# A change to a kernel

A Trainium2 kernel in raw Bass. Each change is traced through the code before it is run; then its result is given, and at the end why.

## The inputs

From the reference program:

~~~python
D_MODEL = 1024
BATCH = 1
SEQ = 2048
DEPTH = 1
DEC_BATCH = 1
DEC_SEQ = 64
PAST_LEN = 256
CHUNK = 64
N_META = 16
HEAD_DIM = 64
SWA_HEADS = 8
SWA_KV_HEADS = 2
SWA_GROUP = SWA_HEADS // SWA_KV_HEADS
WINDOW = 128
WINDOW_CHUNKS = WINDOW // CHUNK
DIFF_HEADS = 4
DIFF_V_DIM = 2 * HEAD_DIM
SWA_Q_W = SWA_HEADS * HEAD_DIM
SWA_KV_W = SWA_KV_HEADS * HEAD_DIM
DIFF_QK_W = DIFF_HEADS * 2 * HEAD_DIM
DIFF_V_W = DIFF_HEADS * DIFF_V_DIM
PROJ_W = SWA_Q_W + 2 * SWA_KV_W + 2 * DIFF_QK_W + DIFF_V_W
MIX_W = SWA_Q_W + DIFF_V_W
D_FF = -(-8 * D_MODEL // (3 * 256)) * 256
ROPE_THETA = 10000.0
NORM_EPS = 1e-6
Q_BLOCK = 128
ATTN_SCALE = HEAD_DIM ** -0.5
kernel_name = 'hymba_swa_sink_diff_attn_stream_step'
_drawn_inputs = setup_inputs
def setup_inputs(seed: int = 0) -> dict:
    key = jax.random.key(seed)
    ks = jax.random.split(key, 24)
    nrm = jax.random.normal
    f32 = jnp.float32
    swa_rows = min(WINDOW, PAST_LEN)
    return {
        'x_prompt': nrm(ks[0], (BATCH, SEQ, D_MODEL), f32),
        'x_sample': nrm(ks[1], (DEC_BATCH, DEC_SEQ, D_MODEL), f32),
        'cache_swa_k': nrm(ks[2], (DEPTH, DEC_BATCH, N_META + swa_rows, SWA_KV_HEADS, HEAD_DIM), f32),
        'cache_swa_v': nrm(ks[3], (DEPTH, DEC_BATCH, N_META + swa_rows, SWA_KV_HEADS, HEAD_DIM), f32),
        'cache_diff_k': nrm(ks[4], (DEPTH, DEC_BATCH, N_META + PAST_LEN, DIFF_HEADS, 2, HEAD_DIM), f32),
        'cache_diff_v': nrm(ks[5], (DEPTH, DEC_BATCH, N_META + PAST_LEN, DIFF_HEADS, DIFF_V_DIM), f32),
        'meta_tokens': nrm(ks[6], (N_META, D_MODEL), f32),
        'norm_mix_g': 1.0 + 0.02 * nrm(ks[7], (DEPTH, D_MODEL), f32),
        'w_in': nrm(ks[8], (DEPTH, D_MODEL, PROJ_W), f32) * D_MODEL ** -0.5,
        'attn_sinks': 0.5 * nrm(ks[9], (DEPTH, SWA_HEADS), f32),
        'lambda_q1': 0.1 * nrm(ks[10], (DEPTH, HEAD_DIM), f32),
        'lambda_k1': 0.1 * nrm(ks[11], (DEPTH, HEAD_DIM), f32),
        'lambda_q2': 0.1 * nrm(ks[12], (DEPTH, HEAD_DIM), f32),
        'lambda_k2': 0.1 * nrm(ks[13], (DEPTH, HEAD_DIM), f32),
        'subln_g': 1.0 + 0.02 * nrm(ks[14], (DEPTH, DIFF_V_DIM), f32),
        'w_out': nrm(ks[15], (DEPTH, MIX_W, D_MODEL), f32) * MIX_W ** -0.5,
        'norm_ffn_g': 1.0 + 0.02 * nrm(ks[16], (DEPTH, D_MODEL), f32),
        'w_gate': nrm(ks[17], (DEPTH, D_MODEL, D_FF), f32) * D_MODEL ** -0.5,
        'w_up': nrm(ks[18], (DEPTH, D_MODEL, D_FF), f32) * D_MODEL ** -0.5,
        'w_down': nrm(ks[19], (DEPTH, D_FF, D_MODEL), f32) * D_FF ** -0.5,
        'final_norm_g': 1.0 + 0.02 * nrm(ks[20], (D_MODEL,), f32),
    }
def setup_inputs(seed=0):
    import zlib
    import numpy as np
    out = dict(_drawn_inputs(seed))
    spreads = {}
    factors = {'attn_sinks': 26.12,
     'lambda_q1': 8.0,
     'subln_g': 5.259,
     'norm_ffn_g': 4.312,
     'final_norm_g': 8.667}
    for name, (base, spread) in spreads.items():
        noise = np.random.default_rng([zlib.crc32(name.encode()), seed]).standard_normal(out[name].shape)
        drawn = base * np.exp(spread * noise) if base else spread * noise
        out[name] = __import__('jax').numpy.asarray(drawn.astype(out[name].dtype))
    for name, factor in factors.items():
        out[name] = (out[name] * factor).astype(out[name].dtype)
    return out
~~~

## The kernel

This version passes the check below. Parts that the changes do not touch are left out, as marked.

~~~python
import math
from contextlib import ExitStack
import numpy as np
import concourse.bass as bass
from concourse import mybir
f32 = mybir.dt.float32
f16 = mybir.dt.float16
bf16 = mybir.dt.bfloat16
i32 = mybir.dt.int32
ACT = mybir.ActivationFunctionType
ALU = mybir.AluOpType
AX = mybir.AxisListType
RMAX = bass.bass_isa.ReduceOp.max
P = 128
D = 1024
KC = D // P
SEQ = 2048
# ... lines 18 to 21 left out
HS = 8
KVS = 2
GRP = HS // KVS
HDIF = 4
HC = 2 * HDIF
# ... lines 27 to 32 left out
NT = SEQ // P
TS = NT
NTT = NT + 1
C_QA, C_KA, C_VA, C_QD, C_KD, C_VD = 0, 512, 640, 768, 1280, 1792
NQ = HS + HC
# ... lines 38 to 40 left out
NKT = NT + 4
# ... lines 42 to 158 left out
def phase_project(g, WH, WL, K1, VH, VL, MW):
    nc, dram = g.nc, g.dram
    with ExitStack() as ctx:
# ... lines 162 to 167 left out
        KN = g.sb("k_split", [P, HC, P], f16, ctx)
# ... lines 169 to 172 left out
        QO = g.sb("qT_hi_hi", [P, HS, P], f16, ctx)
        QT = [g.ps(f"qT_ps{n}", [P, HS * P], f16, ctx) for n in range(2)]
# ... lines 175 to 177 left out
        KT = g.ps("kT_ps", [P, HC * P], f16, ctx)
# ... lines 179 to 196 left out
        with nc.Block() as block:
            @block.sync
            def _(sp):
# ... lines 200 to 209 left out
                def store(i, last):
# ... lines 211 to 219 left out
                    m = slice(DEC, DEC + META)
# ... lines 221 to 231 left out
                def store_q1(i):
                    row, *n = (reg(x) for x in (i * P, 2 * i + 3, 2 * i + 4))
                    for part in range(2):
                        sp.wait_ge(qt_out, n[part])
                        sp.sem_inc(sp_turns, 1)
                        sp.dma_start(g.q1[bass.ds(row, P), HS * P * part:HS * P * (part + 1)],
# ... lines 238 to 240 left out
                def load_cached():
                    sp.wait_ge(lo_ok, NTT)
                    sp.wait_ge(scanned, 3 * NT)
                    for n, (at, rows) in enumerate(((0, P), (P, P), (2 * P, META))):
                        for name, a, b in (("cache_diff_k", 0, HC * HD), ("cache_diff_v", HC * HD, D)):
# ... lines 246 to 278 left out
                sp.wait_ge(stored, STORES * NT + 16 * (9 + n))
# ... lines 280 to 304 left out
            def _(dve):
# ... lines 306 to 336 left out
                def q_lo(i, part, first):
# ... lines 338 to 340 left out
                    h = slice(HS * part, HS * part + HS)
                    c = (C_QA, C_QD)[part]
                    nc.vector.scalar_tensor_tensor(QL[:, h, :], Z[:, c:c + HS * HD].rearrange("p (h d) -> p h d", d=HD), col(S_A),
# ... lines 344 to 378 left out
                for n in range(3):
                    dve.wait_ge(cache_in[n], 32)
                    dve.wait_ge(kt_ok, NTT + n)
                    split_lo(NTT + n, cached[n][:, 0:HC * HD], cached[n][:, HC * HD:D])
            @block.scalar
            def _(act):
# ... lines 385 to 409 left out
                def q_hi(i, part, first):
# ... lines 411 to 415 left out
                    nc.scalar.activation(QH[:, HS * part:HS * part + HS, :].rearrange("p h (r d) -> p h r d", r=2),
                                         Z[:, c:c + HS * HD].rearrange("p (h d) -> p h d", d=HD).unsqueeze(2)
                                         .broadcast_to([P, HS, 2, HD]), ACT.Copy, scale=col(S_A)).then_inc(qh_ok, 1)
                def qT_out(i, part):
                    act.wait_ge(qt_ok, 2 * i + part + 1)
                    act.wait_ge(q1_stored, 16 * (2 * i + part) + 16)
                    nc.scalar.activation(QO[:, :, :], QT[part][:, :].rearrange("p (h n) -> p h n", h=HS),
                                         ACT.Copy).then_inc(qt_out, 1)
                def kT_out(i):
                    act.wait_ge(kt_ok, i + 1)
                    nc.scalar.activation(K1[:, :, bass.ds(i * P, P)], KT[:, :].rearrange("p (h n) -> p h n", h=HC),
# ... lines 427 to 456 left out
                kT_out(NT)
                for part in range(2):
                    qT_out(NT, part)
                for n in range(3):
# ... lines 461 to 463 left out
                    split_hi(NTT + n, cached[n][:, 0:HC * HD], cached[n][:, HC * HD:D])
                    kT_out(NTT + n)
            @block.tensor
            def _(pe):
# ... lines 468 to 477 left out
                def k_transposes(i):
                    pe.wait_ge(kv_lo, i + 1)
                    pe.wait_ge(kt_out, i + 1)
                    for h in range(HC):
                        last = nc.tensor.transpose(KT[:, h * P:(h + 1) * P], KN[:, h, :], g.ident[:, :])
                    last.then_inc(kt_ok, 1)
                def q_transposes(i):
                    for part in range(2):
                        pe.wait_ge(qh_ok, 2 * i + part + 1)
                        pe.wait_ge(qt_out, 2 * i + part + 1)
                        for h in range(HS):
                            last = nc.tensor.transpose(QT[part][:, h * P:(h + 1) * P], QH[:, HS * part + h, :], g.ident[:, :])
                        last.then_inc(qt_ok, 1)
                def product(i, b, k, first):
# ... lines 492 to 498 left out
                    c = slice(384 * k, 384 * (k + 1))
# ... lines 500 to 519 left out
                k_transposes(NT)
                q_transposes(NT)
                for n in range(1, 4):
                    k_transposes(NT + n)
# ... lines 524 to 526 left out
    before = {0: {0: 1, 1: 1, 2: 2}, 1: {0: 2, 1: 3, 2: 3}}[b][w]
    return ((i - b) // 2) * 3 + before
def row_tiles(eng, body):
    body(0, 0, True, False)
    with eng.Fori(1, NT - 1, 2) as i:
        body(i, 1, False, False)
        body(i + 1, 0, False, False)
    body(NT - 1, 1, False, False)
    body(NT, 0, False, True)
def phase_window(g):
    nc, dram = g.nc, g.dram
    with ExitStack() as ctx:
        NW = NT + 4
        W_S, W_CW, W_CM = NT + 1, NT + 2, NT + 3
# ... lines 541 to 546 left out
        QL = g.sb("wq_lo_max", [P, HS, HD + 2], f16, ctx)
        Q1 = [g.sb(f"wqT_hi_hi{n}", [P, HS, P], f16, ctx) for n in range(2)]
        Q2 = [g.sb(f"wqT_lo_max{n}", [HD + 2, HS, P], f16, ctx) for n in range(2)]
# ... lines 550 to 552 left out
        SINK = g.sb("sinks", [P, HS], f32, ctx)
        MX = g.sb("wrow_max", [P, HS], f32, ctx)
        MU = g.sb("wrow_max_used", [P, 3, HS], f32, ctx)
        SX = [g.sb(f"wsink_exps{n}", [P, 2, HS], f32, ctx) for n in range(2)]
        DN = g.sb("wden", [P, 4, GRP], f32, ctx)
        AO = [g.sb(f"wout{n}", [P, HS * HD], f32, ctx) for n in range(2)]
        TQ = g.ps("wqT_ps", [P, HS * P], f16, ctx)
        MP = [g.ps(f"wmax_ps{n}", [P, 512], f32, ctx) for n in range(2)]
        SP = [g.ps(f"ws_ps{n}", [P, 512], f32, ctx) for n in range(3)]
# ... lines 562 to 565 left out
        q_in = [s("q_in0"), s("q_in1")]
# ... lines 567 to 583 left out
        with nc.Block() as block:
            @block.sync
            def _(sp):
                sp.dma_start(KR[:, 1:NT + 2, :], g.scr[:, :].rearrange("(t p) c -> p t c", p=P)).then_inc(kv_in, 16)
                sp.dma_start(SINK[:, :], dram["attn_sinks"].broadcast_to([P, HS])).then_inc(kv_in, 16)
# ... lines 589 to 593 left out
                def load(i, b):
# ... lines 595 to 599 left out
                    sp.dma_start(Q1[b][:, :, :].rearrange("p h n -> p (h n)"), g.q1[bass.ds(row, P), 0:HS * P]).then_inc(q_in[b], 16)
# ... lines 601 to 603 left out
                    sp.dma_start(QL[:, :, 0:HD], g.ql[bass.ds(row, P), 0:HS * HD].rearrange("p (h d) -> p h d", d=HD))\
                        .then_inc(q_in[b], 16)
                load(0, 0)
                def store(i, b):
                    row = i * P if isinstance(i, int) else sp.snap(i * P)
                    sp.wait_ge(o_out, 2 * i + 2)
                    sp.dma_start(g.mix[bass.ds(row, P), 0:HS * HD], AO[b][:, :]).then_inc(stored[b], 16)
# ... lines 611 to 616 left out
                store(NT, 0)
                sp.wait_ge(stored[0], 16 * (NT // 2 + 1))
                sp.wait_ge(stored[1], 16 * (NT // 2))
# ... lines 620 to 631 left out
            def _(dve):
# ... lines 633 to 670 left out
                def p_lo(i, u):
                    v = slice(0, HD) if u % 3 == 1 else slice(0, P)
                    dve.wait_ge(e_ok, 6 * i + u + 1)
                    nc.vector.tensor_tensor(PL[u][:, :, v], PF[u][:, :, v], PH[u][:, :, v], ALU.subtract).then_inc(pl_ok, 1)
                def normalise(i, b, j, first):
# ... lines 676 to 680 left out
                    h = slice(GRP * j, GRP * j + GRP)
# ... lines 682 to 724 left out
                normalise(NT, 0, 1, False)
            @block.scalar
            def _(act):
# ... lines 728 to 738 left out
                def q2T_out(i, b):
                    act.wait_ge(t2_ok, i + 1)
                    nc.scalar.activation(Q2[b][:, :, :], TQ[0:HD + 2, :].rearrange("p (h n) -> p h n", h=HS), ACT.Copy).then_inc(q2_out, 1)
# ... lines 742 to 744 left out
                def exps(i, u, first):
# ... lines 746 to 749 left out
                    parts = {0: ((slice(HD, HD + META), slice(0, P)),),
                             1: ((slice(HD, P), slice(0, HD)),),
                             2: ((slice(0, HD), slice(0, P)), (slice(HD, P), slice(HD, P)))}[u % 3]
# ... lines 753 to 773 left out
            def _(pe):
# ... lines 775 to 783 left out
                def q2T(i):
# ... lines 785 to 787 left out
                    for h in range(HS):
                        last = nc.tensor.transpose(TQ[0:HD + 2, h * P:(h + 1) * P], QL[:, h, :], g.ident[:, :])
                    last.then_inc(t2_ok, 1)
                def row_max(i, b, rounds=range(4)):
                    own, before, meta = key_tiles(i)
                    if 0 in rounds:
                        pe.wait_ge(q_in[b], 32 * x_count(i, b))
                    for r in rounds:
                        if not (isinstance(i, int) and i == 0 and r == 0):
                            pe.wait_ge(red_ok, 4 * i + r - 1)
                        for n in range(2):
                            h, o = 2 * r + n, 208 * n
                            k = SK[:, h // GRP, :]
                            for a, w, c in ((0, HD, before * P + HD), (HD, META, meta * P + HD), (HD + META, P, own * P)):
                                last = nc.tensor.matmul(MP[r % 2][:, o + a:o + a + w], Q1[b][:, h, :], k[:, bass.ds(c, w)],
                                                        start=True, stop=True)
                        last.then_inc(mx_ok, 1)
                def scores(i, b, u, first):
                    j = u // 3
                    if not first:
                        pe.wait_ge(e_ok, 6 * i + u - 2)
                    if u == 0:
                        pe.wait_ge(q2_out, i + 1)
                    t = unit_tile(i, u)
                    h = slice(GRP * j, GRP * j + GRP)
                    nc.tensor.matmul(SP[u % 3][:, :], SK[:, j, bass.ds(t * P, P)], Q1[b][:, h, :], start=True, stop=False)
                    nc.tensor.matmul(SP[u % 3][:, :], SK2[:, j, bass.ds(t * P, P)], Q2[b][:, h, :],
                                     start=False, stop=True).then_inc(s_ok, 1)
                def values(i, u, first):
                    j = u // 3
                    pe.wait_ge(pl_ok, 6 * i + u + 1)
                    if u % 3 == 0 and not first:
                        pe.wait_ge(o_out, 2 * i + j - 1)
                    t = unit_tile(i, u)
                    for h in range(GRP):
                        out = OP[j][:, h * SVW:(h + 1) * SVW]
                        lead = u % 3 == 0 and h == 0
                        nc.tensor.matmul(out, PH[u][:, h, :], vt(SVH, t, j), start=lead, stop=False, skip_group_check=True)
                        nc.tensor.matmul(out, PH[u][:, h, :], vt(SVL, t, j), start=False, stop=False, skip_group_check=True)
                        last = nc.tensor.matmul(out, PL[u][:, h, :], vt(SVH, t, j), start=False, stop=u % 3 == 2,
                                                skip_group_check=True)
                    last.then_inc(av_ok, 1)
                pe.wait_ge(k2_ok, 1)
                row_max(0, 0)
                q2T(0)
                scores(0, 0, 0, True)
                scores(0, 0, 1, True)
                def step(i, b, first, last):
                    for u in range(6):
                        if u < 4:
                            scores(i, b, u + 2, first and u + 2 < 3)
                        if not last:
                            if u == 1:
                                row_max(i + 1, 1 - b, (0, 1))
                            if u == 2:
                                row_max(i + 1, 1 - b, (2, 3))
                            if u == 4:
                                q2T(i + 1)
                            if u == 5:
                                scores(i + 1, 1 - b, 0, False)
                        values(i, u, first)
                    if not last:
                        scores(i + 1, 1 - b, 1, False)
                row_tiles(pe, step)
LAG = 3
RING = 5
# ... lines 854 to 859 stand in the diff
            k, g, c, kind, blocks, rows, parts, cols, buf)
class Group:
    def __init__(self, index, stage, n, h):
        self.index, self.stage, self.n, self.h = index, stage, n, h
        self.frame = n < NT // 4
        self.tile0, self.nq = (4 * n, 4) if self.frame else (TS, 1)
        self.slots = n + 2 if self.frame else 1
class Piece:
    def __init__(self, g, c, runs, outs, cost):
        self.g, self.c, self.runs, self.outs, self.cost = g, c, runs, outs, cost
def unit_shapes(gr):
    every = slice(0, P)
    t0 = gr.tile0
    if gr.frame:
        yield "meta", [(TS, 0, 0, 4)], slice(DEC, DEC + META), ((slice(DEC, DEC + META), slice(0, P)),), 4 * P
        for t in range(t0):
            yield "full", [(t, 0, 0, 4)], every, ((every, slice(0, P)),), 4 * P
        yield "diag", [(t0 + j, j * P, j, 1) for j in range(4)], every, ((every, slice(CH, P)), (slice(0, CH), slice(0, CH))), 4 * P
        yield "full", [(t0, 0, 1, 3), (t0 + 2, 3 * P, 3, 1)], every, ((every, slice(0, P)),), 4 * P
        yield "full", [(t0 + 1, 0, 2, 2)], every, ((every, slice(0, P)),), 2 * P
    else:
        yield "full", [(NT + 1, 0, 0, 1)], every, ((every, slice(0, P)),), P
        yield "full", [(NT + 2, 0, 0, 1)], every, ((every, slice(0, P)),), P
        yield "cached", [(NT + 3, 0, 0, 1)], slice(0, META), ((slice(0, META), slice(0, P)),), P
        yield "new", [(TS, 0, 0, 1)], slice(0, DEC), ((slice(0, DEC), slice(0, P)),), P
def max_pieces(gr):
    t0, n = gr.tile0 * P, gr.n
    for c in range(2):
        if not gr.frame:
            yield Piece(gr, c, [(0, 0, (NT + 1) * P, PAST + META), (0, PAST + META, TS * P, DEC)],
                        [(slice(0, P), [0, PAST + META + DEC], 0, 1, 0)], 0.5)
            continue
        for m in range(n):
            for q in range(4):
                yield Piece(gr, c, [(q, 0, 512 * m, 512)], [(slice(0, P), [0, 512], q, 1, m)], 0.7)
        for a, b in ((0, 3), (1, 2)):
            wa, wb = a * P + CH, b * P + CH
            yield Piece(gr, c, [(a, 0, t0, wa), (b, wa, t0, wb)],
                        [(slice(0, P), [0, wa], a, 1, n), (slice(0, P), [wa, wa + wb], b, 1, n)], 0.9)
        w = META + CH
        runs = []
        for q in range(4):
            runs += [(q, w * q, TS * P + DEC, META), (q, w * q + META, t0 + q * P + CH, CH)]
# ... lines 903 to 909 stand in the diff
        ring = special = 0
        self.prev, self.by_pool, self.lo_count, lo = [], [], [], [0, 0]
        for gr in self.groups:
            self.first.append(len(self.units))
            for c in range(2):
                fulls = 0
                for kind, blocks, rows, parts, cols in unit_shapes(gr):
                    k = len(self.units)
                    if kind == "full":
                        buf = ("full", ring % RING)
                        ring += 1
                    else:
                        buf = (kind, (2 * gr.index + c) % 2)
                    self.units.append(Unit(k, gr, c, kind, blocks, rows, parts, cols, buf))
                    self.prev.append(users.get(buf))
                    users[buf] = k
                    wide = gr.frame and kind == "full" and len(blocks) == 1 and cols == 4 * P
                    pool = wide and fulls % 4 in POOL_FULL
                    fulls += wide
                    self.by_pool.append(pool)
                    lo[pool] += 1
                    self.lo_count.append(lo[pool])
                self.last[gr.index, c] = len(self.units) - 1
        self.K = len(self.units)
        self.first.append(self.K)
        self.stage_first = [self.first[4 * s] for s in range(len(order))] + [self.K]
        self.pieces = [list(max_pieces(gr)) for gr in self.groups]
        self.place_pieces()
    def place_pieces(self):
        w = [0.35 if u.cols == P else 1.4 for u in self.units]
        T = [0.0]
        for x in w:
            T.append(T[-1] + x)
        todo = [p for g in self.pieces[1:] for p in g]
        cum, total = [], 0.0
        for g in self.pieces[1:]:
            total += sum(p.cost for p in g)
            cum.append(total)
        self.at = [[] for _ in range(self.K)]
        done, i = 0.0, 0
        target = 0.0
        for k in range(self.K):
            slope = 0.0
            for g in range(1, len(self.groups)):
                end = self.first[g] - 6
                if end >= k and self.release(self.groups[g].stage) <= end:
                    slope = max(slope, (cum[g - 1] - done) / (T[end + 1] - T[k]))
            target = max(target, done) + slope * w[k]
            while i < len(todo):
                p = todo[i]
                must = self.first[p.g.index] - 6 <= k
                if not must and (done + p.cost / 2 > target or self.release(p.g.stage) > k):
                    break
                self.at[k].append(p)
                done += p.cost
                i += 1
# ... lines 966 to 971 left out
            held[seq % 2] = ("piece", piece_no)
            piece_no, seq = piece_no + 1, seq + 1
        self.q2_bank, self.q2_before = {}, {}
        def transposes(g):
            nonlocal seq
            self.q2_bank[g], self.q2_before[g] = seq % 2, held[seq % 2]
            held[seq % 2] = ("q2", g)
            seq += 1
        transposes(0)
        for k in range(self.K):
            for p in self.at[k]:
                p.no, p.bank, p.before = piece_no, seq % 2, held[seq % 2]
                held[seq % 2] = ("piece", piece_no)
                piece_no, seq = piece_no + 1, seq + 1
            if k + 4 in self.first[1:-1]:
                transposes(self.first.index(k + 4))
        for g in self.pieces:
            g[-1].group_end = max(p.no for p in g)
    def release(self, stage):
        return 0 if stage < 2 else self.stage_first[stage - 1] + 4
    def starts(self, k):
        return self.first.index(k) if k in self.first[1:-1] else None
def phase_differential(g, K1, VH, VL):
    nc, dram = g.nc, g.dram
    plan = DiffPlan()
    units, groups, K = plan.units, plan.groups, plan.K
    with ExitStack() as ctx:
        K2 = g.sb("kT_hi_max", [HD + 2, HC, NKT * P], f16, ctx)
        CM = g.sb("max_row_const", [2, P], f16, ctx)
        QL = [g.sb(f"dq_lo_max{n}", [P, 4, HC, HD + 2], f16, ctx) for n in range(2)]
        Q1 = [g.sb(f"dqT_hi_hi{n}", [P, HC, 4 * P], f16, ctx) for n in range(2)]
        Q2 = [g.sb(f"dqT_lo_max{n}", [HD + 2, 2, 4 * P], f16, ctx) for n in range(2)]
        sizes = {("full", n): 4 * P for n in range(RING)}
        sizes |= {(kind, n): 4 * P for kind in ("meta", "diag") for n in range(2)}
        sizes |= {(kind, n): P for kind in ("cached", "new") for n in range(2)}
        PF = {b: g.sb(f"dp_{b[0]}{b[1]}", [P, w], f32, ctx) for b, w in sizes.items()}
        PH = {b: g.sb(f"dp_hi_{b[0]}{b[1]}", [P, w], f16, ctx) for b, w in sizes.items()}
        PL = {b: g.sb(f"dp_lo_{b[0]}{b[1]}", [P, w], f16, ctx) for b, w in sizes.items()}
        MP_ = g.sb("drow_max_parts", [P, AHEAD, 4, 2, NPIECE_SLOTS], f32, ctx)
        MX = [g.sb(f"drow_max{n}", [P, 4, 2], f32, ctx) for n in range(2)]
        RD = g.sb("dden", [P, 3, 4], f32, ctx)
        O1 = g.sb("dfirst", [P, 4, VD], f32, ctx)
        OD = [g.sb(f"ddiff{n}", [P, 4, VD], f32, ctx) for n in range(2)]
        SQ = g.sb("dsquares", [P, 4, VD], f32, ctx)
        RS = [g.sb(f"dstats{n}", [P, 3, 4], f32, ctx) for n in range(2)]
        CO = g.sb("dconsts", [P, 8], f32, ctx)
        WB = [g.sb(f"w_out_scan{n}", [P, D], f32, ctx) for n in range(2)]
        MB = [g.ps(f"dmax_ps{n}", [P, 512], f32, ctx) for n in range(2)]
        SP = [g.ps(f"ds_ps{n}", [P, 512], f32, ctx) for n in range(2)]
        OP = [g.ps(f"do_ps{c}", [P, 2, 512], f32, ctx) for c in range(2)]
        SC = g.SC
        col = lambda c: SC[:, c:c + 1]
        s = lambda n: g.sem("d_" + n)
        (mrow_ok, zero_ok, t2_ok, q2_out, mx_ok, red_ok, m_ok, m_step, s_ok, e_ok, pl_ok, pool_lo_ok, av_ok, r_step, o_out,
         sq_ok, ss_ok, ms_ok, rs_ok, f_ok, const_ok, wo_scanned) = (s(n) for n in (
             "max_rows_const", "zero", "q2T", "q2_out", "max_ps", "reduced", "max", "max_step", "scores", "exp", "p_lo",
             "pool_p_lo", "av", "recip_step", "o_out", "squares", "square_sum", "mean_square", "rstd", "normed", "consts",
             "w_out_scanned"))
# ... lines 1030 to 1041 stand in the diff
        scale_at = {plan.last[gr.index, 1] + LAG + 5: gr for gr in groups}
        END = K + LAG + 6
# ... lines 1044 to 1055 stand in the diff
                        r = (gr.tile0 + q) * P
                        sp.dma_start(QL[stage % 2][:, q, :, 0:HD], g.ql[r:r + P, HS * HD:].rearrange("p (h d) -> p h d", d=HD))\
# ... lines 1058 to 1073 stand in the diff
                    sp.dma_start(g.mix[r:r + gr.nq * P, c:c + VD].rearrange("(q p) c -> p q c", p=P),
                                 OD[gr.index % 2][:, 0:gr.nq, :]).then_inc(stored[gr.index % 2], 16)
                for stage in range(n_stages):
                    for h in range(HDIF):
                        if h == HDIF - 1 and stage + 2 < n_stages:
                            sp.wait_ge(s_ok, plan.stage_first[stage + 1])
                            load_q1(stage + 2)
                            sp.wait_ge(t2_ok, 4 * stage + 4)
                            load_ql(stage + 2)
                        if stage == n_stages - 1:
                            for m in (2 * h, 2 * h + 1):
                                if m > 1:
                                    sp.wait_ge(wo_scanned, m - 1)
                                sp.dma_start(WB[m % 2][:, :], w_out[m * P:(m + 1) * P, :]).then_inc(wo_in[m % 2], 16)
                        store(groups[4 * stage + h])
                for x in range(2):
                    sp.wait_ge(stored[x], 16 * len(groups) // 2)
            @block.gpsimd
            def _(pool):
                pool.wait_ge(zero_ok, 5)
                def p_lo(u):
                    pool.wait_ge(e_ok, u.k + 1)
                    r = u.rows
                    nc.gpsimd.tensor_tensor(PL[u.buf][r, 0:u.cols], PF[u.buf][r, 0:u.cols], PH[u.buf][r, 0:u.cols],
                                            ALU.subtract).then_inc(pool_lo_ok, 1)
                def squares(gr):
                    pool.wait_ge(o_out, 2 * gr.index + 2)
                    if gr.index:
                        pool.wait_ge(ss_ok, gr.index)
                    v = OD[gr.index % 2][:, 0:gr.nq, :]
                    nc.gpsimd.tensor_tensor(SQ[:, 0:gr.nq, :], v, v, ALU.mult).then_inc(sq_ok, 1)
                def scale(gr):
                    x, q = gr.index % 2, slice(0, gr.nq)
                    pool.wait_ge(ms_ok, gr.index + 1)
                    nc.gpsimd.tensor_tensor(RS[x][:, 2, q], RS[x][:, 1, q], CO[:, 4:4 + gr.nq], ALU.pow).then_inc(rs_ok, 1)
                    pool.wait_ge(rs_ok, gr.index + 1)
                    nc.gpsimd.tensor_tensor(OD[x][:, q, :], OD[x][:, q, :],
                                            RS[x][:, 2, q].unsqueeze(2).broadcast_to([P, gr.nq, VD]), ALU.mult).then_inc(f_ok, 1)
                for k in range(END):
                    if k < K and plan.by_pool[k]:
                        p_lo(units[k])
                    if k in ratio_at and ratio_at[k][1] == 1:
                        squares(ratio_at[k][0])
                    if k in scale_at:
                        scale(scale_at[k])
            @block.vector
            def _(dve):
                nc.vector.memset(CM[:, :], MROW).then_inc(mrow_ok, 1)
                nc.vector.memset(CO[:, 4:8], -0.5).then_inc(zero_ok, 1)
                for n in range(2):
                    for buf in (PF, PH):
                        nc.vector.memset(buf["diag", n][CH:P, :].rearrange("p (j n) -> p j n", n=P)[:, :, 0:CH], 0.0)\
                            .then_inc(zero_ok, 1)
                nc.vector.tensor_scalar(CO[:, 0:1], col(S_A), col(S_A), EPS, ALU.mult, ALU.mult).then_inc(const_ok, 1)
                def reduce_piece(p):
                    dve.wait_ge(mx_ok, p.no + 1)
# ... lines 1130 to 1138 left out
                def maxima(gr):
                    q, hc, Q = slice(0, gr.nq), slice(2 * gr.h, 2 * gr.h + 2), QL[gr.stage % 2]
# ... lines 1141 to 1145 left out
                    if gr.stage > 1:
                        dve.wait_ge(t2_ok, 4 * gr.stage - 4)
# ... lines 1148 to 1150 left out
                    for n in range(gr.nq):
# ... lines 1152 to 1159 left out
                def ratio(gr, c):
                    x = gr.index % 2
                    per, banks = min(2, gr.nq), (gr.nq + 1) // 2
                    dve.wait_ge(av_ok, plan.last[gr.index, c] + 1)
                    O = OP[c][:, 0:banks, 0:per * VW].rearrange("p b (q e) -> p b q e", q=per)
                    R = [RD[:, n, 0:gr.nq].rearrange("p (b q) -> p b q", b=banks) for n in range(3)]
# ... lines 1166 to 1168 left out
                    if c == 0:
                        dve.wait_ge(o_out, 2 * gr.index)
                        nc.vector.tensor_tensor(O1[:, 0:gr.nq, :].rearrange("p (b q) e -> p b q e", b=banks), O[:, :, :, 0:VD],
                                                R[0].unsqueeze(3).broadcast_to(wide), ALU.mult).then_inc(o_out, 1)
                        return
                    nc.vector.tensor_scalar(RD[:, 2, 0:gr.nq], RD[:, 1, 0:gr.nq], col(S_LAM), None, ALU.mult).then_inc(r_step, 1)
# ... lines 1175 to 1178 left out
                    for q in range(gr.nq):
# ... lines 1180 to 1182 left out
                def square_sum(gr):
                    x, q = gr.index % 2, slice(0, gr.nq)
# ... lines 1185 to 1194 left out
                maxima(groups[0])
                dve.wait_ge(const_ok, 1)
                dve.wait_ge(zero_ok, 5)
                for k in range(END):
# ... lines 1199 to 1203 left out
                    if nxt is not None:
                        maxima(groups[nxt])
# ... lines 1206 to 1208 left out
                        square_sum(square_sum_at[k])
                    if k in scan_at:
                        scan_w_out(scan_at[k])
            @block.scalar
            def _(act):
                def q2T_out(gr):
                    act.wait_ge(t2_ok, gr.index + 1)
                    if gr.index > 1:
                        act.wait_ge(s_ok, plan.first[gr.index - 1])
                    src = MB[plan.q2_bank[gr.index]][0:HD + 2, 0:gr.nq * P].bitcast(f16).rearrange("p (c n) -> p c n", c=2)
                    nc.scalar.activation(Q2[gr.index % 2][:, :, 0:gr.nq * P], src, ACT.Copy).then_inc(q2_out, 1)
                def exps(u):
                    act.wait_ge(s_ok, u.k + 1)
                    if plan.prev[u.k] is not None:
                        act.wait_ge(av_ok, plan.prev[u.k] + 1)
                    for dst in (PH, PF):
                        for rows, n in u.parts:
                            view = lambda T: T[rows, 0:u.cols].rearrange("p (j n) -> p j n", n=P)[:, :, n]
                            last = nc.scalar.activation(view(dst[u.buf]), view(SP[u.k % 2]), ACT.Exp,
                                                        scale=SC[rows, S_SC:S_SC + 1])
                    last.then_inc(e_ok, 1)
                act.wait_ge(zero_ok, 5)
                q2T_out(groups[0])
                for k in range(K):
                    exps(units[k])
                    nxt = plan.starts(k + 3)
                    if nxt is not None:
                        q2T_out(groups[nxt])
            @block.tensor
            def _(pe):
                def bank_free(before):
                    if before is not None:
                        kind, n = before
                        pe.wait_ge(red_ok if kind == "piece" else q2_out, n + 1)
                def max_piece(p):
                    bank_free(p.before)
                    hc = 2 * p.g.h + p.c
                    for q, at, key, w in p.runs:
                        last = nc.tensor.matmul(MB[p.bank][:, at:at + w], Q1[p.g.stage % 2][:, hc, q * P:(q + 1) * P],
                                                K1[:, hc, key:key + w], start=True, stop=True)
                    last.then_inc(mx_ok, 1)
                def q2T(gr):
                    pe.wait_ge(m_ok, gr.index + 1)
                    pe.wait_ge(ql_in[gr.stage % 2], q_loads(gr.stage))
                    bank_free(plan.q2_before[gr.index])
                    out = MB[plan.q2_bank[gr.index]][:, :].bitcast(f16)
                    for c in range(2):
                        for q in range(gr.nq):
                            last = nc.tensor.transpose(out[0:HD + 2, (c * gr.nq + q) * P:(c * gr.nq + q + 1) * P],
                                                       QL[gr.stage % 2][:, q, 2 * gr.h + c, :], g.ident[:, :])
                    last.then_inc(t2_ok, 1)
                def scores(u):
                    if u.k > 1:
                        pe.wait_ge(e_ok, u.k - 1)
                    gr = u.g
                    if u.k == plan.first[gr.index]:
# ... lines 1265 to 1272 stand in the diff
                        nc.tensor.matmul(out, K1[:, hc, t * P:(t + 1) * P], Q1[gr.stage % 2][:, hc, q * P:(q + n) * P],
                                         start=True, stop=False)
                        last = nc.tensor.matmul(out, K2[:, hc, t * P:(t + 1) * P], Q2[gr.index % 2][:, u.c, q * P:(q + n) * P],
                                                start=False, stop=True)
                    last.then_inc(s_ok, 1)
                def values(u):
                    pe.wait_ge(pool_lo_ok if plan.by_pool[u.k] else pl_ok, plan.lo_count[u.k])
                    gr = u.g
                    first = u.k == plan.first[gr.index] or u.k - 1 == plan.last[gr.index, 0]
                    if first and gr.index:
                        pe.wait_ge(o_out, 2 * gr.index - 1 + u.c)
                    r = u.rows
                    for t, at, q0, n in u.blocks:
                        for q in range(q0, q0 + n):
                            out = OP[u.c][:, q // 2, (q % 2) * VW:(q % 2 + 1) * VW]
                            ph, pl = (B[u.buf][r, at + (q - q0) * P:at + (q - q0 + 1) * P] for B in (PH, PL))
                            lead = first and q % 2 == 0
                            nc.tensor.matmul(out, ph, vt(VH, t, gr.h, r), start=lead, stop=False, skip_group_check=True)
                            nc.tensor.matmul(out, ph, vt(VL, t, gr.h, r), start=False, stop=False, skip_group_check=True)
# ... lines 1292 to 1311 stand in the diff
                        q2T(groups[nxt])
                    if k >= LAG:
                        values(units[k - LAG])
def phase_scales(g, WO, WOL, MW, GF):
    nc, dram = g.nc, g.dram
    with ExitStack() as ctx:
        W32 = g.sb("wout32", [P, KC, D], f32, ctx)
        SG, SO = (g.sb(n, [P, 1], f32, ctx) for n in ("gain_sub", "gain_sub_scaled"))
        TI = g.sb("tmp_int2", [P, 4], i32, ctx)
        MA = g.sb("max_parts", [P, 4], f32, ctx)
        MB = g.sb("max_everywhere", [P, 4], f32, ctx)
        EX = g.sb("exponents", [P, 4], f32, ctx)
        s = lambda n: g.sem("o0_" + n)
        w_k = [s(f"chunk_in{k}") for k in range(KC)]
        small_in, local, everywhere, step, scales_ok, hi_ok = (
            s(n) for n in ("small_in", "max_local", "max_all", "dve_step", "scales", "hi"))
        SC = g.SC
        col = lambda c: SC[:, c:c + 1]
        scale = lambda k: col(S_O) if k < KC // 2 else SO[:, 0:1]
        with nc.Block() as block:
            @block.sync
            def _(sp):
                sp.dma_start(SG[:, :], dram["subln_g"]).then_inc(small_in, 16)
                sp.dma_start(GF[:, :], dram["norm_ffn_g"]).then_inc(small_in, 16)
                for k in range(KC):
                    sp.dma_start(W32[:, k, :], dram["w_out"][0, k * P:(k + 1) * P, :]).then_inc(w_k[k], 16)
            @block.gpsimd
            def _(pool):
                pool.wait_ge(local, 1)
                nc.gpsimd.partition_all_reduce(MB[:, :], MA[:, :], P, RMAX).then_inc(everywhere, 1)
            @block.vector
            def _(dve):
                link = Chain(dve, step)
                dve.wait_ge(small_in, 32)
                link(nc.vector.tensor_scalar(SG[:, :], SG[:, :], 1.0 - LAM_INIT, None, ALU.mult))
                link(nc.vector.tensor_scalar(g.MO[:, 2 * KC:4 * KC], g.MO[:, 2 * KC:4 * KC], SG[:, :], None, ALU.mult))
                link(nc.vector.tensor_reduce(MA[:, 0:1], g.MO[:, :], AX.X, ALU.max, apply_absolute_value=True))
                mw = MW[:, :].rearrange("p (i w) -> p i w", w=3)
                link(nc.vector.tensor_reduce(MA[:, 1:2], mw[:, :, 0:2], AX.XY, ALU.max))
                link(nc.vector.tensor_reduce(MA[:, 2:3], mw[:, :, 2:3], AX.XY, ALU.max))
                nc.vector.tensor_reduce(MA[:, 3:4], GF[:, :], AX.X, ALU.max, apply_absolute_value=True).then_inc(local, 1)
                dve.wait_ge(everywhere, 1)
                exponent(nc, link, EX[:, :], TI[:, :], MB[:, :])
                link(nc.vector.tensor_scalar(EX[:, :], EX[:, :], 30.0, 220.0, ALU.max, ALU.min))
                E_o, E_gu, E_d, E_g = (EX[:, n:n + 1] for n in range(4))
                pow2(nc, link, col(S_O), col(S_F0), col(S_T), TI[:, 0:1], E_o, -1.0, 265.0)
                pow2(nc, link, col(S_OD), col(S_F2), col(S_T), TI[:, 0:1], col(S_F0), -1.0, 245.0)
                link(nc.vector.tensor_tensor(col(S_F2), col(S_F0), col(S_F1), ALU.add))
                pow2(nc, link, col(S_OA), col(S_F2), col(S_T), TI[:, 0:1], col(S_F2), -1.0, 381.0)
                link(nc.vector.tensor_tensor(SO[:, 0:1], SG[:, :], col(S_O), ALU.mult))
                dve.sem_inc(scales_ok, 1)
                link(nc.vector.tensor_tensor(col(S_F3), E_g, E_gu, ALU.add))
                pow2(nc, link, col(S_G), col(S_F4), col(S_T), TI[:, 0:1], col(S_F3), -1.0, 393.0)
                pow2(nc, link, col(S_GI), col(S_F5), col(S_T), TI[:, 0:1], col(S_F4), -1.0, 246.0)
                pow2(nc, link, col(S_ACT), col(S_F6), col(S_T), TI[:, 0:1], col(S_F3), -2.0, 626.0)
                link(nc.vector.tensor_tensor(col(S_F5), col(S_F5), col(S_F6), ALU.add))
# ... lines 1368 to 1383 left out
def phase_output(g, WO, WOL, H, N2):
    nc, dram = g.nc, g.dram
    with ExitStack() as ctx:
# ... lines 1387 to 1404 left out
        half = slice(0, D // 2), slice(D // 2, D)
        with nc.Block() as block:
# ... lines 1407 to 1435 left out
            def _(dve):
# ... lines 1437 to 1479 left out
                norm_lo(NT)
                n2_lo_out(NT)
            @block.scalar
            def _(act):
# ... lines 1484 to 1521 left out
                norm_hi(NT)
                n2_hi_out(NT)
            @block.tensor
            def _(pe):
# ... lines 1526 to 1563 left out
                normT(NT)
# ... lines 1565 to 1570 left out
def phase_ffn(g, H, N2, GF):
    nc, dram = g.nc, g.dram
    with ExitStack() as ctx:
# ... lines 1574 to 1604 left out
        with nc.Block() as block:
            @block.sync
            def _(sp):
                with sp.Fori(0, PAIRS) as i:
                    c, r0, r1, n = (sp.snap(x) for x in (i * (2 * P), i * (2 * P), i * (2 * P) + P, KC * i + 1))
                    sp.wait_ge(gu_lo, n)
                    for half in range(2):
                        for w in range(2):
                            k = slice(KC // 2 * half, KC // 2 * (half + 1))
# ... lines 1614 to 1620 left out
                for t in range(NTT):
                    sp.wait_ge(n_ok, t + 1)
                    if t < NT:
# ... lines 1624 to 1639 left out
            def _(dve):
# ... lines 1641 to 1655 left out
                def act_lo(i, t, f):
                    dve.wait_ge(ah_ok[f], TB * i + t + 1)
                    v = slice(t * TBW, (t + 1) * TBW)
                    nc.vector.tensor_tensor(AL[:, f, v], AF[f][:, :], AH[:, f, v], ALU.subtract).then_inc(al_ok, 1)
                def add(i, t, n):
                    dve.wait_ge(y_ok, YS * i + 2 * t + n + 2)
                    rows = P if t < NT else DEC
# ... lines 1663 to 1740 left out
            def _(pe):
                pe.sem_inc(y_ok, 1)
                def gate_up(i, t, f):
                    pe.wait_ge(mul_ok[f], TB * i + t + 1)
                    for w in range(2):
                        for k in range(KC):
                            c = slice(f * P, (f + 1) * P)
# ... lines 1748 to 1753 left out
                def down(i, t, n, bank, rows):
                    out = YP[bank][0:rows, :]
                    c = slice(n * 512, (n + 1) * 512)
# ... lines 1757 to 1762 left out
                def step(i, last):
# ... lines 1764 to 1775 left out
                    for a, z in ((1, whole), (whole, NT // 2)):
# ... lines 1777 to 1784 left out
                    for n in range(2):
                        pe.wait_ge(h_ok, YS * i + 2 * NT + n - 2)
                        down(i, NT, n, n, DEC)
                steps(pe, step)
def build(nc, dram):
    g = Prog(nc, dram, ExitStack())
    with g.ctx:
# ... lines 1792 to 1796 left out
        g.q1 = nc.dram_tensor("qT_scratch", (NTT * P, NQ * P), f16).ap()
# ... lines 1798 to 1801 left out
        with ExitStack() as att:
            nk, nv = HC * NKT * P, NKT * HDIF * VW
            KV = g.sb("keys_values", [P, nk + 2 * nv], f16, att)
            K1 = KV[:, 0:nk].rearrange("p (h n) -> p h n", h=HC)
# ... lines 1806 to 1824 left out
_OUT = [("y_prompt", (SEQ, D), (1, SEQ, D)), ("y_sample", (DEC, D), (1, DEC, D)),
        ("p_swa_k", (META + WIN, KVS * HD), (1, 1, META + WIN, KVS, HD)),
        ("p_swa_v", (META + WIN, KVS * HD), (1, 1, META + WIN, KVS, HD)),
        ("p_diff_k", (META + SEQ, HC * HD), (1, 1, META + SEQ, HDIF, 2, HD)),
# ... lines 1829 to 1831 left out
        ("s_diff_k", (DEC, HC * HD), (1, 1, DEC, HDIF, 2, HD)),
# ... lines 1833 to 1864 left out
~~~

## The check

Each version is built for the chip and then run in the instruction-level simulator with its race detector on. The run must end, and the outputs must be finite and agree with the reference within bounds. A version can fail by a data race, a semaphore race, a deadlock, NaN or inf, wrong values, a read of memory that it has not written, or a refusal by the build. The simulator fills memory that was never written with NaN and refuses most reads of bytes that still belong to an earlier tile.

## Change 1, to the kernel above

~~~diff
--- before.py
+++ after.py
@@ -854,6 +854,7 @@
 NPIECE_SLOTS = 6
 AHEAD = 8
 POOL_FULL = (0, 1, 2)
+STAGE_ORDER = (0, 1, 2, NT // 4, 3)
 class Unit:
     def __init__(self, k, g, c, kind, blocks, rows, parts, cols, buf):
         self.k, self.g, self.c, self.kind, self.blocks, self.rows, self.parts, self.cols, self.buf = (
@@ -903,7 +904,7 @@
         yield Piece(gr, c, runs, [(slice(0, CH), [0, META], 0, 4, n + 1), (slice(CH, P), [0, w], 0, 4, n + 1)], 0.8)
 class DiffPlan:
     def __init__(self):
-        order = [NT // 4] + list(range(NT // 4))
+        order = STAGE_ORDER
         self.groups = [Group(4 * s + h, s, n, h) for s, n in enumerate(order) for h in range(HDIF)]
         self.units, self.first, self.last = [], [], {}
         users = {}
@@ -1030,12 +1031,13 @@
         stored = [s("stored0"), s("stored1")]
         q_in = [s(f"q1_in{n}") for n in range(2)]
         ql_in = [s(f"ql_in{n}") for n in range(2)]
-        k2_in = [s(f"k2_in{n}") for n in range(3)]
+        k2_in = [s(f"k2_in{n}") for n in range(NT // 4)]
         wo_in = [s(f"w_out_in{n}") for n in range(2)]
         vt = lambda V, t, h, rows: V[rows, (t * HDIF + h) * VW:(t * HDIF + h + 1) * VW]
         w_out = dram["w_out"].rearrange("a m d -> (a m) d")
         n_stages = len(plan.stage_first) - 1
         q_loads = lambda stage: 16 * sum(groups[4 * x].nq for x in range(stage + 1) if (x - stage) % 2 == 0)
+        q1_loads = lambda stage: q_loads(stage) + (0 if stage % 2 else 16 * groups[0].nq)
         scan_at = {plan.first[4 * (n_stages - 1) + m // 2] + 16 + 8 * (m % 2): m for m in range(KC)}
         ratio_at = {plan.last[gr.index, c] + LAG + 1: (gr, c) for gr in groups for c in range(2)}
         square_sum_at = {plan.last[gr.index, 1] + LAG + 3: gr for gr in groups}
@@ -1044,12 +1046,13 @@
         with nc.Block() as block:
             @block.sync
             def _(sp):
-                def load_q1(stage):
+                def load_q1(stage, heads=slice(0, HC)):
                     gr = groups[4 * stage]
                     for q in range(gr.nq):
                         r = (gr.tile0 + q) * P
-                        sp.dma_start(Q1[stage % 2][:, :, q * P:(q + 1) * P],
-                                     g.q1[r:r + P, HS * P:].rearrange("p (h n) -> p h n", n=P)).then_inc(q_in[stage % 2], 16)
+                        sp.dma_start(Q1[stage % 2][:, heads, q * P:(q + 1) * P],
+                                     g.q1[r:r + P, (HS + heads.start) * P:(HS + heads.stop) * P].rearrange("p (h n) -> p h n", n=P))\
+                            .then_inc(q_in[stage % 2], 16)
                 def load_ql(stage):
                     gr = groups[4 * stage]
                     for q in range(gr.nq):
@@ -1058,16 +1061,18 @@
                             .then_inc(ql_in[stage % 2], 16)
                 def copy_keys(n, a, b):
                     sp.dma_start(K2[0:HD, :, a * P:b * P], K1[0:HD, :, a * P:b * P]).then_inc(k2_in[n], 16)
-                load_q1(0)
+                load_q1(0, slice(0, 2))
+                copy_keys(0, NT, NKT)
                 load_ql(0)
-                copy_keys(0, NT, NKT)
+                copy_keys(0, 0, 4)
                 sp.wait_ge(mrow_ok, 1)
                 sp.dma_start(K2[HD:HD + 2, :, :].rearrange("p h n -> p (h n)").rearrange("p (m n) -> p m n", n=P),
                              CM[:, :].unsqueeze(1).broadcast_to([2, HC * NKT, P])).then_inc(k2_in[0], 16)
+                load_q1(0, slice(2, HC))
                 load_q1(1)
                 load_ql(1)
-                copy_keys(1, 0, 4)
-                copy_keys(2, 4, NT)
+                for n in range(1, NT // 4):
+                    copy_keys(n, 4 * n, 4 * n + 4)
                 def store(gr):
                     sp.wait_ge(f_ok, gr.index + 1)
                     r, c = gr.tile0 * P, HS * HD + gr.h * VD
@@ -1265,8 +1270,8 @@
                         pe.wait_ge(q2_out, gr.index + 1)
                     if u.k in plan.stage_first:
                         stage = plan.stage_first.index(u.k)
-                        if stage < 3:
-                            pe.wait_ge(k2_in[stage], 32 if stage == 0 else 16)
+                        if gr.frame:
+                            pe.wait_ge(k2_in[gr.n], 48 if gr.n == 0 else 16)
                     hc = 2 * gr.h + u.c
                     for t, at, q, n in u.blocks:
                         out = SP[u.k % 2][:, at:at + n * P]
@@ -1292,20 +1297,20 @@
                             last = nc.tensor.matmul(out, pl, vt(VH, t, gr.h, r), start=False,
                                                     stop=u.k == plan.last[gr.index, u.c], skip_group_check=True)
                     last.then_inc(av_ok, 1)
-                pe.wait_ge(q_in[0], q_loads(0))
+                pe.wait_ge(q_in[0], 16 * groups[0].nq)
                 for p in plan.pieces[0]:
                     max_piece(p)
                 q2T(groups[0])
                 scores(units[0])
                 scores(units[1])
-                seen = 0
+                seen = -1
                 for k in range(K + LAG):
                     if k + 2 < K:
                         scores(units[k + 2])
                     for p in plan.at[k] if k < K else ():
                         if p.g.stage > seen:
                             seen = p.g.stage
-                            pe.wait_ge(q_in[seen % 2], q_loads(seen))
+                            pe.wait_ge(q_in[seen % 2], q1_loads(seen))
                         max_piece(p)
                     nxt = plan.starts(k + 4)
                     if nxt is not None:
~~~

### Trace

1. The diff, hunk by hunk.
 - `STAGE_ORDER = (0, 1, 2, NT // 4, 3)`: with NT = 16, the sample group (n = 4) moves from stage 0 to stage 3. `DiffPlan` takes this order.
 - `k2_in` grows from 3 semaphores to 4. `q1_loads` adds 64 to even stages.
 - `load_q1` takes a range of heads. Stage 0 of Q1[0] is loaded in two parts, heads 0:2 and 2:8, both on `q_in[0]`.
 - K2 copies: tiles 16:20 and 0:4 plus the CM rows go on `k2_in[0]`; tiles 4n:4n+4 go on `k2_in[n]`.
 - `scores` waits on `k2_in[gr.n]` at a frame stage's first unit.
 - PE prologue waits `q_in[0]` for 64; `seen` starts at -1; piece waits use `q1_loads`.

2. Plan indices. `enumerate(order)` gives stages 0..4 with n = 0, 1, 2, 4, 3. Group 0 is a frame, tile0 = 0, nq = 4. Its units per c are meta, diag, full, full, so 8 units per group and `stage_first[1]` = 32. Group 12 is the first sample group, with 4 units per c. Groups 16..19 have n = 3, t0 = 12: 1+12+1+2 = 16 units per c. A tuple works in `range(len(order))`. The indexing closes.

3. K2 data. Are all key tiles landed before reads? Stage 0 (n = 0) waits `k2_in[0]` >= 48; the increments are copy 16:20, copy 0:4 and CM, 3 x 16 = 48, the full total. Its units read tiles 0..3 and TS = 16. Stage 1 waits `k2_in[1]` >= 16 for tiles 4:8, stage 2 `k2_in[2]` for 8:12, stage 4 `k2_in[3]` for 12:16. Stage 3 has no wait and reads tiles 17, 18, 19 and 16, all covered by the 48 already met on PE. Rows 64:66 for every tile come from CM, also in the 48. Every count is a full total, so no partial completion can satisfy these.

4. `q_in` totals. q_in[0]: stage 0 gives 64 + 64, stage 2 gives 64, stage 4 gives 64: 128, 192, 256. `q1_loads(0)` = 64+64 = 128; `q1_loads(2)` = 128+64 = 192; `q1_loads(4)` = 192+64 = 256. q_in[1]: stage 1 gives 64, stage 3 with nq = 1 gives 16: `q1_loads(3)` = 80. Totals match, and `ql_in` follows `q_loads` with 64, 128, 192 on parity 0.

5. Can the full stage 0 wait be missed? Group 1 has first = 8, so its pieces are due by k = 2; the first has stage 0 > seen = -1 and waits 128 before `Q1` heads 2 and 3 are read. Group 0's pieces and units use hc = 0 and 1 only, inside heads 0:2. The later scores of groups 1..3 follow that wait on PE. Heads 2:8 are therefore protected.

6. Does the prologue wait protect heads 0:2? SP issues `load_q1(0, slice(0, 2))`: four DMAs, q = 0..3, each `.then_inc(q_in[0], 16)`. Then come copy, `load_ql(0)`, copy, `sp.wait_ge(mrow_ok, 1)`, CM, then `load_q1(0, slice(2, HC))`: four more DMAs on the same `q_in[0]`. PE does `pe.wait_ge(q_in[0], 16 * groups[0].nq)`, which is >= 64, while the total that may arrive is 128. Is the second batch held back until PE's wait has passed or the first batch has landed? The only wait between is `mrow_ok`, raised by DVE's first memset of CM, which depends on neither. SP has no wait on `q_in[0]`, `mx_ok` or `s_ok` there.

7. Does the common queue order the increments? The Trainium skill, in DMA: Bandwidth & Descriptors, says completion is not FIFO per issuing engine. It states that two DMAs in flight sharing one semaphore let a wait for the earlier pass on the later one's engine completions, with stale data seen on trn2. Concretely, three of the first batch at 16 each give 48, the fourth at some lower count, and a second-batch DMA fills the remainder to 64. PE then runs `max_piece` over `Q1[0][:, 0, 3*P:4*P]` although tile q = 3 may not have landed. Different sets of increments meet the wait of 64, so this suspicion stays open to the end.

8. Was that ambiguity there before? The removed form loaded stage 0 once, and `load_q1(2)`, the next increment of `q_in[0]`, stood behind `sp.wait_ge(s_ok, plan.stage_first[1])`, after PE had passed its wait. The new second batch has no such gate. For the later waits: 192 and 256 are each requested only after prior loads were consumed; load 2 is issued after `s_ok` >= 32, after PE's 128 wait. `load_q1(4)` waits for `s_ok` at stage_first[3], after PE's 192 wait. These are unambiguous.

9. Deadlock check. SP in stage 2, h = 3 waits `s_ok` >= stage_first[3], then issues `load_q1(4)`, then waits `t2_ok` >= 12, then issues `load_ql(4)`. Pieces of stage 4 have release = stage_first[3] + 4, and group 16 starts 32 units after stage_first[3], so their due point, +26, lies behind release. Stores of groups 8..10 that stand before it depend only on finished groups. The 128 wait at k = 0 needs only `mrow_ok`. No cycle appears.

10. PSUM and operands. Sample units after frame units write OP[c] bank 0 with `lead` at q = 0, ordered by `o_out`. `q2T` with nq = 1 writes columns 0:256 in f16, and `q2T_out` reads f32 columns 0:128 bitcast to the same 256. The DMA slices have matching shapes: [128, 2, 128] against g.q1 columns 1024:1280, and heads 2:8 against 1280:2048. These are legal. Part of `maxima` and `reduce_piece` is left out; it rests on group fields that keep their meaning.

11. Weighing. The reorder, K2 counts and totals hold. The one fault is the wait for 64 on `q_in[0]`, which eight unordered DMAs of 16 can meet in different combinations. It exists on the first PE instruction of the phase. The same fault implies an unordered write and read of Q1[0], but the semaphore is the root and is likely to be reported as such; values could well be right in a run. The forecast is a semaphore race on `q_in[0]`.

Verdict before the run: it fails with a semaphore race (chance of passing: 8 in 100).

### Result

The version failed with a semaphore race.

~~~text
SemaphoreRace: SP (I-4424) increments semaphore 124:d_q1_in0 from 64 to 80 and is not ordered after PE (I-8189)'s wait for it >= 64, which can be met by SP (I-4412) (incremented it to 16), SP (I-4413) (incremented it to 32), SP (I-4414) (incremented it to 48), SP (I-4415) (incremented it to 64) and also by SP (I-4413) (incremented it to 32), SP (I-4414) (incremented it to 48), SP (I-4415) (incremented it to 64) and this update: on hardware the wait may pass after either.
~~~

## Trying a fix

Steps 6 and 7 already found this fault. The message's SP I-4412 to I-4415 are `load_q1(0, slice(0, 2))`, and I-4424 opens `load_q1(0, slice(2, HC))`. A repair must order it after PE's wait for 64, or after the four increments counted there; an SP wait supplies the latter and needs no new semaphore.

~~~diff
--- before.py
+++ after.py
@@ -1069,4 +1069,5 @@
                 sp.dma_start(K2[HD:HD + 2, :, :].rearrange("p h n -> p (h n)").rearrange("p (m n) -> p m n", n=P),
                              CM[:, :].unsqueeze(1).broadcast_to([2, HC * NKT, P])).then_inc(k2_in[0], 16)
+                sp.wait_ge(q_in[0], 16 * groups[0].nq)
                 load_q1(0, slice(2, HC))
                 load_q1(1)
~~~

Only the four transfers of heads 0:2 can bring `q_in[0]` to 64 before SP goes on, so each later increment is ordered after those four. The totals 128, 192 and 256 are unchanged. SP waits for its own transfers, already issued, so no cycle arises. The remaining risk is a second fault of the new stage order in `maxima`, `reduce_piece` or the buffers, parts of which are left out; none is visible in the printed lines. Chance of passing: 88 in 100.

The patched version passed the check.

The pass confirms that ordering the second batch behind `q_in[0]` >= 64 removes the race, and that no second fault shows in the simulator; the patched version was not run on a chip. The patch cures the fault. It gives up overlap: heads 2:8, the stage 1 loads and the `k2_in[1]` to `k2_in[3]` copies are now issued only after heads 0:2 have landed. Such an order is not the only repair, as the try had it: a semaphore of its own for the first batch, with PE's first wait on it and the later totals lowered to match, would leave no other increment to meet that wait, and would keep that overlap.

## Why change 1 failed

The deciding rule comes from the Trainium skill's page DMA: Bandwidth & Descriptors: completion is not FIFO per issuing engine, and two DMAs in flight on one semaphore can meet a wait meant for the earlier.

The fault is real on a chip too: PE could run `max_piece` on parts of `Q1[0]`, heads 0 and 1, that have not landed; the page reports stale data from this pattern on trn2.

In the passing kernel one DMA loaded stage 0, and the next load on `q_in[0]` stood behind the `s_ok` wait.

The trace in hindsight. The forecast was right. Steps 6 and 7 decided it. The recounts hold: 128, 192, 256 and 80 in step 4, 48 for `k2_in[0]` in step 3, 32 units before stage 1 in step 2. The patched version's pass supports steps 3, 9 and 10 in the simulator, since it keeps the stage order and the K2 copies. Step 10 rested partly on left-out lines of `maxima` and `reduce_piece`.

To carry over. When one load is split into batches on a shared DMA semaphore, check for each partial-count wait that no later batch can be in flight before it passes, unless that batch is issued only after the first has landed. If one can, the wait does not show that the first batch landed.
